# Final expert batch and closing RMSNorm: regrouped w2 loads, wider first output piece, earlier final-gain broadcast, and TensorE in the tail's manual schedule

A Trainium2 kernel in Tile, reviewed for correctness before it was run.

## The reference

~~~python
import jax, jax.numpy as jnp
from jax import lax
import numpy as np
D_MODEL = 1024
BATCH = 1
SEQ = 256
DEPTH = 1
RET_HEADS = 4
RET_DK = 256
RET_DV = 256
RET_CHUNK = 128
MLA_HEADS = 8
MLA_NOPE = 128
MLA_ROPE = 64
MLA_V = 128
MLA_Q_LORA = 384
MLA_KV_LORA = 256
ATTN_BLOCK = 128
ROPE_THETA = 10000.0
N_GROUPS = 4
EXPERTS_PER_GROUP = 8
TOP_K = 2
D_EXPERT = 256
EPS = 1e-6
RET_QK_W = RET_HEADS * RET_DK
RET_V_W = RET_HEADS * RET_DV
MLA_V_W = MLA_HEADS * MLA_V
SPLITS = [RET_QK_W, RET_QK_W, RET_V_W, RET_V_W, MLA_Q_LORA, MLA_KV_LORA, MLA_ROPE, D_MODEL, D_MODEL]
IN_W = sum(SPLITS)
kernel_name = "hybrid_retention_mla_hiermoe_adaln"
def rmsnorm(x, g):
    xf = x.astype(jnp.float32)
    y = xf * lax.rsqrt(jnp.mean(xf * xf, axis=-1, keepdims=True) + EPS)
    return (y * g.astype(jnp.float32)).astype(x.dtype)
def modulate(x, shift, scale):
    return x * (1.0 + scale) + shift
def rope_tables(pos, dim):
    inv = ROPE_THETA ** (-jnp.arange(0, dim, 2, dtype=jnp.float32) / dim)
    ang = pos[:, None] * inv[None, :]
    return jnp.cos(ang), jnp.sin(ang)
def apply_rope(x, cos, sin):
    x1, x2 = jnp.split(x.astype(jnp.float32), 2, axis=-1)
    cos = cos[None, :, None, :]
    sin = sin[None, :, None, :]
    return jnp.concatenate([x1 * cos - x2 * sin, x2 * cos + x1 * sin], axis=-1).astype(x.dtype)
def retention(q, k, v):
    b, s, h, dk = q.shape
    dv = v.shape[-1]
    c = RET_CHUNK
    n = s // c
    log_gamma = jnp.log1p(-jnp.exp2(-5.0 - jnp.arange(h, dtype=jnp.float32)))
    idx = jnp.arange(c, dtype=jnp.float32)
    rel = idx[:, None] - idx[None, :]
    decay_in = jnp.where(rel[None] >= 0, jnp.exp(log_gamma[:, None, None] * jnp.maximum(rel, 0.0)[None]), 0.0)
    xi = jnp.exp(log_gamma[:, None] * (idx[None, :] + 1.0))
    zeta = jnp.exp(log_gamma[:, None] * (c - 1.0 - idx[None, :]))
    chunk_decay = jnp.exp(log_gamma * c)
    def to_chunks(t):
        return t.astype(jnp.float32).reshape(b, n, c, h, t.shape[-1]).transpose(1, 0, 2, 3, 4)
    qc = to_chunks(q)
    kc = to_chunks(k) * (dk ** -0.5)
    vc = to_chunks(v)
    def step(state, inp):
        qi, ki, vi = inp
        scores = jnp.einsum('bihd,bjhd->bhij', qi, ki) * decay_in[None]
        y = jnp.einsum('bhij,bjhe->bihe', scores, vi) + jnp.einsum('bihd,hi,bhde->bihe', qi, xi, state)
        state = state * chunk_decay[None, :, None, None] + jnp.einsum('bjhd,hj,bjhe->bhde', ki, zeta, vi)
        return state, y
    state0 = jnp.zeros((b, h, dk, dv), jnp.float32)
    _, ys = lax.scan(step, state0, (qc, kc, vc))
    return ys.transpose(1, 0, 2, 3, 4).reshape(b, s, h, dv)
def head_norm(y):
    mu = jnp.mean(y, axis=-1, keepdims=True)
    var = jnp.mean(jnp.square(y - mu), axis=-1, keepdims=True)
    return (y - mu) * lax.rsqrt(var + EPS)
def mla(c_q, c_kv, k_pe, q_norm, kv_norm, w_uq, w_ukv, cos, sin):
    b, s, _ = c_q.shape
    q = (rmsnorm(c_q, q_norm) @ w_uq).reshape(b, s, MLA_HEADS, MLA_NOPE + MLA_ROPE)
    q_nope, q_pe = q[..., :MLA_NOPE], q[..., MLA_NOPE:]
    q_pe = apply_rope(q_pe, cos, sin)
    kv = (rmsnorm(c_kv, kv_norm) @ w_ukv).reshape(b, s, MLA_HEADS, MLA_NOPE + MLA_V)
    k_nope, v = kv[..., :MLA_NOPE], kv[..., MLA_NOPE:]
    k_pe = apply_rope(k_pe[:, :, None, :], cos, sin)[:, :, 0, :]
    scale = (MLA_NOPE + MLA_ROPE) ** -0.5
    outs = []
    for blk in range(s // ATTN_BLOCK):
        lo = blk * ATTN_BLOCK
        hi = lo + ATTN_BLOCK
        scores = (jnp.einsum('bqhd,bkhd->bhqk', q_nope[:, lo:hi], k_nope[:, :hi])
                  + jnp.einsum('bqhr,bkr->bhqk', q_pe[:, lo:hi], k_pe[:, :hi])).astype(jnp.float32) * scale
        mask = (lo + jnp.arange(ATTN_BLOCK))[:, None] >= jnp.arange(hi)[None, :]
        p = jax.nn.softmax(jnp.where(mask, scores, -jnp.inf), axis=-1).astype(v.dtype)
        outs.append(jnp.einsum('bhqk,bkhd->bqhd', p, v[:, :hi]))
    return jnp.concatenate(outs, axis=1).reshape(b, s, MLA_V_W)
def token_mixer(u, w_in, w_ret_o, q_norm, kv_norm, w_uq, w_ukv, w_mla_o, w_out, ret_rope, mla_rope):
    b, s, _ = u.shape
    proj = u @ w_in
    offs = np.cumsum(SPLITS)[:-1].tolist()
    rq, rk, rv, rg, c_q, c_kv, k_pe, gate_ret, gate_mla = jnp.split(proj, offs, axis=-1)
    rq = apply_rope(rq.reshape(b, s, RET_HEADS, RET_DK), *ret_rope)
    rk = apply_rope(rk.reshape(b, s, RET_HEADS, RET_DK), *ret_rope)
    rv = rv.reshape(b, s, RET_HEADS, RET_DV)
    y_ret = head_norm(retention(rq, rk, rv)).reshape(b, s, RET_V_W).astype(u.dtype)
    y_ret = (jax.nn.silu(rg) * y_ret) @ w_ret_o
    y_mla = mla(c_q, c_kv, k_pe, q_norm, kv_norm, w_uq, w_ukv, *mla_rope) @ w_mla_o
    merged = jax.nn.sigmoid(gate_ret) * y_ret + jax.nn.sigmoid(gate_mla) * y_mla
    return merged @ w_out
def hier_moe(u, w_grp, b_grp, w_exp, b_exp, w1, w3, w2):
    b, s, d = u.shape
    t = u.reshape(-1, d)
    n_tok = t.shape[0]
    grp_logits = (t @ w_grp).astype(jnp.float32) + b_grp.astype(jnp.float32)
    grp_prob = jax.nn.softmax(grp_logits, axis=-1)
    _, g_sel = lax.top_k(grp_logits, 1)
    p_grp = jnp.take_along_axis(grp_prob, g_sel, axis=-1)
    exp_logits = ((t @ w_exp).astype(jnp.float32) + b_exp.astype(jnp.float32)).reshape(n_tok, N_GROUPS, EXPERTS_PER_GROUP)
    in_grp = jnp.take_along_axis(exp_logits, g_sel[:, :, None], axis=1)[:, 0]
    top_val, top_idx = lax.top_k(in_grp, TOP_K)
    top_w = jax.nn.softmax(top_val, axis=-1) * p_grp
    exp_w = jnp.sum(jax.nn.one_hot(top_idx, EXPERTS_PER_GROUP, dtype=jnp.float32) * top_w[..., None], axis=1)
    gate = jax.nn.one_hot(g_sel[:, 0], N_GROUPS, dtype=jnp.float32)[:, :, None] * exp_w[:, None, :]
    out = jnp.zeros_like(t)
    for gi in range(N_GROUPS):
        hid = jax.nn.silu(jnp.einsum('td,edf->tef', t, w1[gi])) * jnp.einsum('td,edf->tef', t, w3[gi])
        hid = hid * gate[:, gi, :, None].astype(hid.dtype)
        out = out + jnp.einsum('tef,efd->td', hid, w2[gi])
    return out.reshape(b, s, d)
def setup_inputs(seed: int = 0) -> dict:
    key = jax.random.key(seed)
    ks = jax.random.split(key, 24)
    L = DEPTH
    G, E, F = N_GROUPS, EXPERTS_PER_GROUP, D_EXPERT
    def nrm(k, shape, fan_in, scale=1.0):
        return jax.random.normal(k, shape, jnp.float32) * (scale * fan_in ** -0.5)
    def gain(k, shape):
        return 1.0 + 0.02 * jax.random.normal(k, shape, jnp.float32)
    return {
        "x": jax.random.normal(ks[0], (BATCH, SEQ, D_MODEL), jnp.float32),
        "c": jax.random.normal(ks[1], (BATCH, D_MODEL), jnp.float32),
        "w_ada": nrm(ks[2], (L, D_MODEL, 6 * D_MODEL), D_MODEL, 0.5),
        "b_ada": 0.02 * jax.random.normal(ks[3], (L, 6 * D_MODEL), jnp.float32),
        "norm1": gain(ks[4], (L, D_MODEL)),
        "norm2": gain(ks[5], (L, D_MODEL)),
        "w_in": nrm(ks[6], (L, D_MODEL, IN_W), D_MODEL),
        "w_ret_o": nrm(ks[7], (L, RET_V_W, D_MODEL), RET_V_W),
        "q_norm": gain(ks[8], (L, MLA_Q_LORA)),
        "kv_norm": gain(ks[9], (L, MLA_KV_LORA)),
        "w_uq": nrm(ks[10], (L, MLA_Q_LORA, MLA_HEADS * (MLA_NOPE + MLA_ROPE)), MLA_Q_LORA),
        "w_ukv": nrm(ks[11], (L, MLA_KV_LORA, MLA_HEADS * (MLA_NOPE + MLA_V)), MLA_KV_LORA),
        "w_mla_o": nrm(ks[12], (L, MLA_V_W, D_MODEL), MLA_V_W),
        "w_out": nrm(ks[13], (L, D_MODEL, D_MODEL), D_MODEL),
        "w_grp": nrm(ks[14], (L, D_MODEL, G), D_MODEL),
        "b_grp": 0.01 * jax.random.normal(ks[15], (L, G), jnp.float32),
        "w_exp": nrm(ks[16], (L, D_MODEL, G * E), D_MODEL),
        "b_exp": 0.01 * jax.random.normal(ks[17], (L, G * E), jnp.float32),
        "w1": nrm(ks[18], (L, G, E, D_MODEL, F), D_MODEL),
        "w3": nrm(ks[19], (L, G, E, D_MODEL, F), D_MODEL),
        "w2": nrm(ks[20], (L, G, E, F, D_MODEL), F),
        "final_norm": gain(ks[21], (D_MODEL,)),
    }
def reference(x, c, w_ada, b_ada, norm1, norm2, w_in, w_ret_o, q_norm, kv_norm, w_uq, w_ukv, w_mla_o, w_out,
              w_grp, b_grp, w_exp, b_exp, w1, w3, w2, final_norm):
    s = x.shape[1]
    pos = jnp.arange(s, dtype=jnp.float32)
    ret_rope = rope_tables(pos, RET_DK)
    mla_rope = rope_tables(pos, MLA_ROPE)
    c_act = jax.nn.silu(c)
    h = x
    for l in range(DEPTH):
        mod = (c_act @ w_ada[l] + b_ada[l])[:, None, :]
        sh1, sc1, g1, sh2, sc2, g2 = jnp.split(mod, 6, axis=-1)
        u = modulate(rmsnorm(h, norm1[l]), sh1, sc1)
        h = h + g1 * token_mixer(u, w_in[l], w_ret_o[l], q_norm[l], kv_norm[l], w_uq[l], w_ukv[l],
                                 w_mla_o[l], w_out[l], ret_rope, mla_rope)
        u = modulate(rmsnorm(h, norm2[l]), sh2, sc2)
        h = h + g2 * hier_moe(u, w_grp[l], b_grp[l], w_exp[l], b_exp[l], w1[l], w3[l], w2[l])
    return rmsnorm(h, final_norm)
_drawn_inputs = setup_inputs
def setup_inputs(seed=0):
    import zlib
    import numpy as np
    out = dict(_drawn_inputs(seed))
    spreads = {}
    factors = {'b_ada': 2.9,
     'norm1': 8.0,
     'norm2': 5.221,
     'q_norm': 8.0,
     'kv_norm': 8.0,
     'b_grp': 8.0,
     'b_exp': 23.635,
     'final_norm': 7.704}
    for name, (base, spread) in spreads.items():
        noise = np.random.default_rng([zlib.crc32(name.encode()), seed]).standard_normal(out[name].shape)
        drawn = base * np.exp(spread * noise) if base else spread * noise
        out[name] = __import__('jax').numpy.asarray(drawn.astype(out[name].dtype))
    for name, factor in factors.items():
        out[name] = (out[name] * factor).astype(out[name].dtype)
    return out
~~~

## The kernel before

This version passed the check below.

Parts that the change does not touch are left out, as marked.

~~~python
import math
from collections import deque
from contextlib import ExitStack
import numpy as np
import concourse.bass as bass
import concourse.tile as tile
from concourse import mybir
F32 = mybir.dt.float32
F32R = mybir.dt.float32r
BF16 = mybir.dt.bfloat16
I32 = mybir.dt.int32
AF = mybir.ActivationFunctionType
ALU = mybir.AluOpType
AX = mybir.AxisListType
PSUM = bass.MemoryType.PSUM
D = 1024
EPS = 1e-6
CAP = 32
NEG = -1e30
FILL, MARK = 3.0e38, 3.2e38
NSLOT = 27
MLA_SCALE = 192.0 ** -0.5
MARGIN = 3, 1, 0
LOOK = 2
QB = ("w1", 0), ("w3", 0), ("w3", 7)
HELD = 4
ADA = [0, 0, 0, 0, 0, 0, 0, 1, 2, 1, 0, 0, 2, 1, 2, 0, 0, 5, 0, 3, 0, 1, 0, 0, 0, 1, 4, 0, 1, 1, 2, 1, 0, 3, 1, 0, 0, 0, 0, 0, 1, 0, 1, 0, 0, 0, 0, 0, 0, 0, 0, 1]
SIDE = [0, 0, 3, 1, 1, 2, 0, 1, 0, 3, 0, 2, 1, 1, 0, 0, 1, 1, 0, 1, 1, 0, 1, 1, 0, 2, 0, 2, 1, 2, 1, 2, 1, 0, 1, 1, 2, 1, 0, 1, 3, 1, 1, 1, 1, 1, 1, 1, 1, 1, 1, 1]
ADA_LEAD = -2
XI = 46
RET_AT = 30
ATT_STEPS = ("s0",), ("s1",), ("t0",), ("o0", "t1", "s2"), ("o1", "s3"), ("t2",), ("o2", "t3"), ("o3",)
RET_STEPS = ("s0",), ("s1", "v0"), ("s2", "v1"), ("t0", "s3", "v2"), ("t1", "v3"), ("t2",), ("t3",)
# ... lines 34 to 38 left out
SCRATCH = 1024
RING = 3
CLOSE = 6
FIRST = 4
RES_AT = 1
OVER_AT = 3
PACE_AT, PACE = 19, 2
C_ID, C_IOTA, C_END = 0, 128, 160
F_DEC, F_COS, F_SIN, F_MASK, F_CC, F_SS, F_END = 0, 1024, 1280, 1536, 1664, 1792, 1920
# ... lines 48 to 77 left out
class Slots:
# ... lines 79 to 82 left out
    def alloc(self, name, dt=F32):
        assert self.left, f"no slot for {name}"
        i = self.left.popleft()
        t = self.tile(i, dt)
        self.on_event()
        return Slot(self, i, t)
    def tile(self, i, dt):
        return self.pool.tile([128, self.width], dt, name=f"{self.prefix}{i}", tag=f"{self.prefix}{i % self.n}", bufs=1)
# ... lines 91 to 93 left out
class Ring:
# ... lines 95 to 100 left out
    def alloc(self, name, dt):
# ... lines 102 to 104 left out
        return Slot(self, i, self.slots.tile(i, dt))
    def release(self, i):
        if self.open:
            self.left.append(i)
        else:
            self.slots.release(i)
    def close(self):
# ... lines 112 to 114 left out
class Loads:
    def __init__(self, slots, plan):
        self.slots, self.todo, self.there = slots, deque(), {}
        self.plan, self.log, self.now, self.held = plan, {"act": [0], "done": {}}, 0, 0
        self.inside = False
        self.margin = 0
        if plan is None:
            slots.left.extend(range(slots.n, 400))
        slots.on_event = self.event
    def add(self, key, fn):
        self.todo.append((key, fn))
    def event(self):
        if self.inside:
            return
        self.now += 1
        if self.plan is None:
            used = 400 - len(self.slots.left) - len(self.there)
            self.log["act"].append(used)
        else:
            self.pump()
    def issue(self):
        key, fn = self.todo.popleft()
        self.inside = True
        s = self.slots.alloc(f"ld_{key}")
        self.inside = False
        fn(s.t)
        self.there[key] = s
        if self.plan is not None:
            for t in range(self.now, self.plan["done"][key] + 1):
                self.plan["act"][t] += 1
    def pump(self):
        while self.todo and self.slots.left:
            key = self.todo[0][0]
            if max(self.plan["act"][self.now:self.plan["done"][key] + 1]) >= self.slots.n - self.margin:
                break
            self.issue()
    def get(self, key):
        while key not in self.there:
            self.issue()
        return self.there[key]
    def done(self, key):
        s = self.there.pop(key)
        self.log["done"][key] = self.now
        s.free()
def body(ctx, tc, A, out, plan=None):
    nc = tc.nc
    T, V, S, G, Q = nc.tensor, nc.vector, nc.scalar, nc.gpsimd, nc.sync
    st = ctx.enter_context(tc.tile_pool(name="st", bufs=1))
    sp = ctx.enter_context(tc.tile_pool(name="sp", bufs=1))
    pp = ctx.enter_context(tc.tile_pool(name="pp", bufs=1, space=PSUM))
    SL = Slots(sp, NSLOT, 2048, "s")
    PB = Slots(pp, 8, 512, "b")
    LD = Loads(SL, plan)
# ... lines 168 to 172 left out
    cst = st.tile([128, C_END], F32, name="cst")
# ... lines 174 to 178 left out
    def row_load(r0, name, n0=0, n=None):
        v = A[name].rearrange("o n -> (o n)") if len(A[name].shape) == 2 else A[name]
        n = n or v.shape[0]
        S.dma_start(rows[r0:r0 + n // 128, :], v[n0:n0 + n].rearrange("(r c) -> r c", c=128))
    row_load(0, "c")
    S.dma_start(cst, A["cst"])
    def ld_ada_early(k):
        def fn(t):
            v = t.rearrange("p (k s n) -> p k s n", k=8, s=2)
            for s in range(2):
                Q.dma_start(v[:, :, s, :], w_ada[:, :, s * 1024 + k * 128:s * 1024 + (k + 1) * 128])
        return fn
    def ld(view, src):
        def fn(t):
            n = 1
            for d in src.shape[1:]:
                n *= d
            Q.dma_start(t[:, :n].rearrange(view[0], **view[1]) if view else t[:, :n], src)
        return fn
    def ld_k(src):
        return ld(("p (k n) -> p k n", dict(k=src.shape[1])), src)
    LD.add(("ada", 0), ld_ada_early(0))
    LD.issue()
# ... lines 202 to 204 left out
    row_load(16, "b_ada", 0, 2048)
    row_load(32, "q_norm")
    row_load(35, "kv_norm")
    for k in range(8):
        if k < 7:
            LD.add(("ada", k + 1), ld_ada_early(k + 1))
        LD.add(("e0", k), ld_k(w_in[:, k:k + 1, 4096:4800]))
        LD.add(("e1", k), ld_k(w_in[:, k:k + 1, 0:512]))
    uq = A["w_uq"][0].rearrange("(k p) n -> p k n", p=128)
    ukv = A["w_ukv"][0].rearrange("(k p) n -> p k n", p=128)
    def sq(name):
        return A[name][0].rearrange("(k p) n -> p k n", p=128)
    wants = [(0.5, "fc", ld(None, A["fc"])), (0.5, "uqA", ld_k(uq[:, 0:2, 0:768])), (0.5, "uqC", ld_k(uq[:, 2:3, :])),
             (4.5, "uqB", ld_k(uq[:, 0:2, 768:1536])), (4.5, "ukv0", ld_k(ukv[:, :, 0:1024])),
             (8.5, "ukv1", ld_k(ukv[:, :, 1024:2048]))]
    i = 0
    for name, c0 in (("rq1", 512), ("rk0", 1024), ("rk1", 1536), ("rv0", 2048), ("rv1", 2560), ("rg0", 3072), ("rg1", 3584),
                     ("gr0", 4800), ("gr1", 5312), ("gm0", 5824), ("gm1", 6336), ("w_mla_o", 0), ("w_mla_o", 512),
                     ("w_ret_o", 0), ("w_ret_o", 512)):
        for half in range(2):
            src = sq(name) if name in A else w_in
            key = (name + str(c0 // 512) if name in A else name, half)
            wants.append((i - LOOK, key, ld_k(src[:, 4 * half:4 * half + 4, c0:c0 + 512])))
            i += 2
    ada_steps = [u for u, n in enumerate(ADA) for _ in range(n)]
    for i in range(16):
        part, kp = (3, 4, 2, 5)[i // 4], i % 4
        wants.append((ada_steps[9 * (i // 4) + 2 * kp] + ADA_LEAD, ("ada2", part, kp),
                      ld_k(w_ada[:, 2 * kp:2 * kp + 2, part * 1024:(part + 1) * 1024])))
    for _, key, fn in sorted(wants, key=lambda w: w[0]):
        LD.add(key, fn)
    for kp in range(4):
        LD.add(("wo", kp), ld_k(sq("w_out")[:, 2 * kp:2 * kp + 2, :]))
    def ew(name, e):
        g, i = divmod(e, 8)
        k = 8 if name != "w2" else 2
        return A[name][0, g, i].rearrange("(p k) n -> p k n", k=k)
    def ld_w2q(q):
        def fn(t):
            src = A["w2"][0, 3, 4:8, :, q * 256:(q + 1) * 256].rearrange("e (p k) n -> p k e n", k=2)
            dst = t.rearrange("p (k e n) -> p k e n", k=2, e=4)
            w = 128 if q == 3 else 256
            for n in range(0, 256, w):
                for k in range(2):
                    Q.dma_start(dst[:, k, :, n:n + w], src[:, k, :, n:n + w])
        return fn
    def ld_quarter(name, b, kp):
        src = A[name][0, b // 2, b % 2 * 4:b % 2 * 4 + 4].rearrange("e (p c k) n -> p e c (k n)", c=4, k=2)
        return ld(("p (e n) -> p e n", dict(e=4)), src[:, :, kp])
    def ld_fn(t):
        Q.dma_start(t[0:1, 1024:2048], A["final_norm"][None, :])
    for b in range(8):
        for name in ("w1", "w3"):
            for j in range(4):
                LD.add((name, 4 * b + j), ld_quarter(name, b, j) if (name, b) in QB else ld_k(ew(name, 4 * b + j)))
            if (name, b) == ("w1", 7):
                LD.add("fn", ld_fn)
        for j in range(4):
            if b < 7:
                LD.add(("w2", 4 * b + j), ld_k(ew("w2", 4 * b + j)))
    for q in range(4):
        LD.add(("w2", 28 + q), ld_w2q(q))
    cols2 = st.tile([128, 8], F32, name="n2c")
    wr = st.tile([128, 8, 36], F32, name="wr")
    brow = st.tile([1, 36], F32, name="brow")
    ident = cst[:, C_ID:C_ID + 128]
    one = st.tile([128, 1], F32, name="one")
    G.memset(one, 1.0)
    ones = one[:, 0:1].to_broadcast([128, 128])
    oneb = st.tile([128, 1], BF16, name="oneb")
    G.memset(oneb, 1.0)
    onesb = oneb[:, 0:1].to_broadcast([128, 128])
    utri = st.tile([128, 128], BF16, name="utri")
    G.affine_select(utri, onesb, pattern=[[1, 128]], compare_op=ALU.is_gt, fill=0.0, base=0, channel_multiplier=-1)
    mhalf = st.tile([128, 8], F32, name="mhalf")
    G.memset(mhalf, -0.5)
    sml = st.tile([128, 256], F32, name="sml")
    sml_n = [0]
    def small(n):
        if sml_n[0] + n > 256:
            sml_n[0] = 0
        a = sml[:, sml_n[0]:sml_n[0] + n]
        sml_n[0] += n
        return a
    def rsqrt(dst, src, scale, eps):
        n = src.shape[-1]
        t = small(n)
        V.tensor_scalar(t, src, scale, eps, op0=ALU.mult, op1=ALU.add)
        G.tensor_tensor(dst, t, mhalf[:, :n], ALU.pow)
    def copy(eng, o, i):
        if eng is S:
            S.activation(o, i, AF.Copy)
        else:
            V.tensor_copy(o, i)
    def mm3(o, l, r, start, stop):
        T.matmul(o, l[0], r[0], start=start, stop=False, skip_group_check=True)
        T.matmul(o, l[1], r[0], start=False, stop=False, skip_group_check=True)
        return T.matmul(o, l[0], r[1], start=False, stop=stop, skip_group_check=True)
    def keep_warm(n, after=None):
        pb = bank()
        with tc.issue_after(after) if after is not None else ExitStack():
            for _ in range(n):
                T.matmul(pb.t, onesb, oneb[:, 0:1].to_broadcast([128, 512]), start=True, stop=True)
# ... lines 308 to 322 left out
    def freed_as_read(name):
        return lambda i: hl_act[name][i // 2].free() if i % 2 else None
    shc = st.tile([128, 8], F32, name="shc")
    acl = st.tile([128, 8], F32, name="acl")
    def ada_mm(k, pa):
        ev = ev_s.t[:, 256 * (k % 2):256 * (k % 2 + 1)]
        t = LD.get(("ada", k)).t.rearrange("p (k n) -> p k n", k=8)
        for j in range(8):
            i = T.matmul(pa.t[32 * (j % 4):32 * (j % 4) + 32, :256], csb[:, j, :], t[:, j, :], start=j < 4, stop=j >= 4,
                         skip_group_check=True, tile_position=(0, 32 * (j % 4)))
        LD.done(("ada", k))
        V.tensor_copy(ev, pa.t[:, :256])
        return ev, i.ins
# ... lines 336 to 341 left out
    def mod_of(k, pa, ev):
        for i in range(2):
            T.transpose(pa.t[:, 256 + i * 128:256 + (i + 1) * 128], ev[:, i * 128:(i + 1) * 128], ident)
        sc = small(2)
        V.tensor_reduce(sc, pa.t[:, 256:512].rearrange("p (i j r) -> p i j r", i=2, j=4)[:, :, :, 0], AX.X, ALU.add)
        V.scalar_tensor_tensor(acl[:, k:k + 1], sc[:, 1:2], bsc1[:, k:k + 1], colt[:, 8 + k:9 + k], op0=ALU.add,
                               op1=ALU.mult)
        V.tensor_add(shc[:, k:k + 1], sc[:, 0:1], colt[:, 16 + k:17 + k])
        pa.free()
    def u_of(k, px):
        last_u[0] = S.activation(uf[:, k, :], px.t[:, 0:256], AF.Identity, bias=shc[:, k:k + 1], scale=acl[:, k:k + 1]).ins
        hi, lo = hi_lo("u", k)
        S.activation(hi, uf[:, k, :], AF.Copy)
        V.tensor_tensor(lo, uf[:, k, :], hi, ALU.subtract)
        px.free()
    u_blk = blk_of("u")
    def split(src, n):
        s = ring.alloc("hl", F32R)
        k = src.shape[1]
        hi = s.t[:, :k * n].rearrange("p (k n) -> p k n", k=k)
        lo = s.t[:, 1024:1024 + k * n].rearrange("p (k n) -> p k n", k=k)
        S.activation(hi, src, AF.Copy)
        V.tensor_tensor(lo, src, hi, ALU.subtract)
        return s, hi, lo
    def early_w(k):
        e0 = LD.get(("e0", k)).t[:, :704].rearrange("p (k n) -> p k n", k=1)
        return e0[:, :, 0:352], e0[:, :, 352:704]
    start = ExitStack()
    start.enter_context(tc.manual_schedule(engines={T.engine, V.engine, S.engine}))
    colt = st.tile([128, 40], F32, name="colt")
    cs = st.tile([128, 8], F32, name="cs")
    G.memset(csb, 0.0)
    pb = bank()
    T.transpose(pb.t[:, :8], rows[:8, :], cst[:8, C_ID:C_ID + 8])
    th = small(8)
    S.activation(th, pb.t[:, 0:8], AF.Tanh, scale=0.5)
    V.tensor_scalar(th, th, 0.5, 0.5, op0=ALU.mult, op1=ALU.add)
    V.tensor_mul(cs, th, pb.t[:, 0:8])
# ... lines 380 to 385 left out
    bsc1 = st.tile([128, 8], F32, name="bsc1")
# ... lines 387 to 389 left out
    keep_warm(WARM0[1])
    ss = small(4).rearrange("p (b h) -> p b h", b=2)
    for b in range(2):
        S.activation(xh[:, b, 0:512], x[:, b, 0:512], AF.Square, accum_out=ss[:, b, 0:1])
        V.scalar_tensor_tensor(xh[:, b, 512:1024], x[:, b, 512:1024], 1.0, x[:, b, 512:1024], op0=ALU.mult, op1=ALU.mult,
                               accum_out=ss[:, b, 1:2])
    rst = small(2)
    V.tensor_reduce(rst, ss, AX.X, ALU.add)
    rsqrt(rst, rst, 1.0 / D, EPS)
    mod_of(0, pa0, ev0)
    def scaled(b, c0, c1):
        if b:
            V.tensor_scalar(xh[:, 1, c0:c1], x[:, 1, c0:c1], rst[:, 1:2], None, op0=ALU.mult)
        else:
            S.activation(xh[:, 0, c0:c1], x[:, 0, c0:c1], AF.Copy, scale=rst[:, 0:1])
    scaled(0, 0, 128)
    scaled(1, 0, 128)
# ... lines 407 to 425 left out
    for k in range(8):
        hl = hl0 if k == 0 else []
        for w in early_w(k)[len(hl):]:
            hl.append(split(w, 352))
        LD.done(("e0", k))
        hl.append(split(LD.get(("e1", k)).t[:, :512].rearrange("p (k n) -> p k n", k=1), 512))
        LD.done(("e1", k))
        if 0 < k < 7:
            px, pa = x_turned(k + 1), bank()
            ev = ada_mm(k + 1, pa)[0]
        for n in range(2):
# ... lines 437 to 440 left out
            if (n, k) == (0, 0):
                start.close()
                early = ExitStack()
                early.enter_context(tc.manual_schedule(engines={T.engine}))
                px = x_turned(1)
            if n == (k == 0) and k < 7:
# ... lines 447 to 460 left out
    def weights(key, half, kp, w):
        t = LD.get((key, half)).t[:, :4 * w].rearrange("p (k n) -> p k n", k=4)
        r = split(t[:, 2 * kp:2 * kp + 2, :], w)
        if kp == 1:
            LD.done((key, half))
        return r
    def tok_units(key, w, act, post, last=None):
# ... lines 468 to 525 left out
    def tabs():
        if "fc" not in fcs:
            fcs["fc"] = LD.get("fc").t
        return fcs["fc"]
    def rope_post(kind, first):
# ... lines 531 to 542 left out
    def v_post(n):
        def post(b, acc):
            if "v" not in qk:
                qk["v"] = SL.alloc("rv")
            S.activation(qk["v"].t[:, b * 1024 + n * 512:b * 1024 + (n + 1) * 512], acc, AF.Copy)
        return post
    def silu_post(n):
# ... lines 550 to 567 left out
    mact = blk_of("m")
    def act_split(name, i, src):
        if i % 2 == 0:
            hl_act.setdefault(name, []).append(SL.alloc(name, F32R))
# ... lines 572 to 600 left out
    def mla_prep():
# ... lines 602 to 751 left out
        def att_scores(pr):
# ... lines 753 to 764 left out
            P = [probs(pr, i) for i in range(2)]
# ... lines 766 to 782 left out
        def att_turn(pr):
            for i in range(2):
                P = probs(pr, i)
# ... lines 786 to 863 left out
    a2c = st.tile([128, 8], F32, name="a2c")
    s2c = st.tile([128, 8], F32, name="s2c")
    r0 = st.tile([128, 36], F32, name="r0")
# ... lines 867 to 999 left out
    for i, u in enumerate(units):
        if i == RET_AT:
            ret_it[0] = retention()
        if i == XI:
            hp_s = SL.alloc("hp")
            hp = hp_s.t.rearrange("p (b k q) -> p b k q", b=2, k=8)
            for b in range(2):
                S.activation(hp[:, b], x[:, b, :].rearrange("p (q k) -> p k q", k=8), AF.Copy)
            x_s.free()
        if i == i_o:
# ... lines 1010 to 1035 left out
    rs2 = st.tile([128, 6], F32, name="rs2")
    rstd2, ss2 = rs2[:, 0:2], rs2[:, 2:6]
    Lg = st.tile([128, 2, 43], F32, name="Lg")
    Gt = st.tile([128, 2, 32], F32, name="Gt")
    Mb = st.tile([128, 2, 32], BF16, name="Mb")
    rk1 = st.tile([128, 2, 32], F32, name="rk1")
    rt_t = st.tile([128, 2, 128], F32, name="rt")
# ... lines 1043 to 1046 left out
    def wout_tail(b, i):
        kp, n = divmod(8 - HELD + i, 2)
        s, hi, lo = wo_last[i].hl
        g = 2 if (b, i) == (1, HELD - 1) else 1
        for j in range(g):
            c = slice(j * 8 // g, (j + 1) * 8 // g)
# ... lines 1053 to 1057 left out
    def h_of(b):
        for n in range(2):
            o = hp[:, b, :, n * 64:(n + 1) * 64]
            a = oacc[n][b].t.rearrange("p (q k) -> p k q", k=8)
            g = 2 if (b, n) == (1, 1) else 1
            for j in range(g):
                c = slice(j * 8 // g, (j + 1) * 8 // g)
                V.tensor_add(o[:, c, :], a[:, c, :], o[:, c, :])
            S.activation(oacc[n][b].t.rearrange("p (k q) -> p k q", k=8), hp[:, b, :, n * 64:(n + 1) * 64],
                         AF.Square, scale=1.0 / 32, accum_out=ss2[:, 2 * b + n:2 * b + n + 1])
            oacc[n][b].free()
    def h_rstd(b):
# ... lines 1070 to 1085 left out
    def route(b):
        R = rt_t[:, b, :]
# ... lines 1088 to 1091 left out
        V.scalar_tensor_tensor(t32.rearrange("p (g e) -> p g e", g=4),
                               gr[:, 7:11][:, :, None].to_broadcast([128, 4, 8]), MARK,
                               Lg[:, b, 11:43].rearrange("p (g e) -> p g e", g=4), op0=ALU.is_equal, op1=ALU.mult)
        V.tensor_reduce(exx[:, 0:8], t32.rearrange("p (g e) -> p e g", g=4), AX.X, ALU.add)
        V.max(e8, exx)
        V.tensor_scalar(ohg, gr[:, 7:11], MARK, None, op0=ALU.is_equal)
# ... lines 1098 to 1101 left out
    def gates(b):
        R = rt_t[:, b, :]
        g8, e8, er, ohg, ing = R[:, 0:8], R[:, 20:28], R[:, 28:42], R[:, 74:78], R[:, 78:86]
        c, e4, t8, w8 = R[:, 92:96], R[:, 96:100], R[:, 100:108], R[:, 108:116]
        V.tensor_scalar(c[:, 0:1], g8[:, 7:8], -1.0, None, op0=ALU.mult)
        S.activation(e4, Lg[:, b, 7:11], AF.Exp, bias=c[:, 0:1], accum_out=c[:, 1:2])
        V.tensor_sub(c[:, 2:3], e8[:, 7:8], e8[:, 6:7])
        S.activation(c[:, 2:3], c[:, 2:3], AF.Exp)
# ... lines 1110 to 1126 left out
    S01 = st.tile([128, 2, 4, 32], F32, name="S01")
    Sr = sml.rearrange("p (b s) -> p b s", b=2)
    GT = rt_t.rearrange("p b n -> p (b n)")
# ... lines 1130 to 1142 left out
    def gather_out(pg, us):
# ... lines 1144 to 1146 left out
        for k4 in range(2):
# ... lines 1148 to 1150 left out
            for kk in range(4):
                k = 4 * k4 + kk
                o, p_ = ug[:, k, :], pb.t[:, kk * 128:(kk + 1) * 128]
                if kk % 2:
                    i = V.tensor_scalar(o, p_, a2c[:, k:k + 1], s2c[:, k:k + 1], op0=ALU.mult, op1=ALU.add)
                else:
                    S.activation(o, p_, AF.Identity, bias=s2c[:, k:k + 1], scale=a2c[:, k:k + 1])
            pb.free()
        return i
# ... lines 1160 to 1163 left out
    def first_out(pg, ks):
        for k in ks:
            o, p_ = ug[:, k, :], pg[k % 4].t[:, k // 4 * 128:k // 4 * 128 + 128]
            if k % 2:
                i = V.tensor_scalar(o, p_, a2c[:, k:k + 1], s2c[:, k:k + 1], op0=ALU.mult, op1=ALU.add)
            else:
                S.activation(o, p_, AF.Identity, bias=s2c[:, k:k + 1], scale=a2c[:, k:k + 1])
            if k > 3:
                pg[k % 4].free()
# ... lines 1173 to 1180 left out
    def hidden_mm(bt, m, ks):
        name = ("w1", "w3")[m]
        ph = ph_of[m]
        cut = (name, bt) in QB
        for k in ks:
            c = k // 2 if cut else 0
            for j in range(4):
                if cut:
                    w = LD.get((name, 4 * bt + c)).t.rearrange("p (e k n) -> p e k n", e=4, k=2)[:, j, k % 2, :]
                else:
                    w = LD.get((name, 4 * bt + j)).t.rearrange("p (k n) -> p k n", k=8)[:, k, :]
                i = T.matmul(ph.t[32 * j:32 * j + 32, 0:256], ug[:, k, 32 * j:32 * j + 32], w,
                             start=k == 0, stop=k == 7, skip_group_check=True, tile_position=(0, 32 * j))
            if cut and k % 2:
                LD.done((name, 4 * bt + c))
            if cut and bt == 7 and k % 2:
                keep_warm(WARM7[m], i.ins)
        return i
    router = ExitStack()
    router.enter_context(tc.manual_schedule(engines={T.engine, V.engine}))
    for i in range(HELD):
        wout_tail(0, i)
# ... lines 1203 to 1210 left out
    wout_tail(1, 3)
    hl_act["m"][1].free()
    h_of(1)
    ranks(0)
    rows_of(g2b, g2b, (0,))
    h_turned(1, 2)
    onehot(0, 0)
    h_rstd(1)
    logits(1)
    pg = [bank() for _ in range(4)]
    ph_of[:] = bank(), bank()
    first_mm(pg, 0)
    route(1)
    keep_warm(WARM2)
    ranks(1)
    onehot(0, 1)
    rows_of(g2b, g2b, (1,))
    keep_warm(WARM3)
    first_mm(pg, 1, range(FIRST))
    first_out(pg, range(FIRST))
    hidden_mm(0, 0, range(2))
    first_mm(pg, 1, range(FIRST, 8))
    last_v = first_out(pg, range(FIRST, 8)).ins
    router.close()
    cnt = st.tile([1, 2], F32, name="cnt")
    cnti = st.tile([1, 1], I32, name="cnti")
    def combine_weights(bt):
        e4 = slice(4 * bt, 4 * bt + 4)
        pb = bank()
        for b in range(2):
            V.tensor_tensor(S01[:, b], S01[:, b], Gt[:, b, e4][:, :, None].to_broadcast([128, 4, 32]), ALU.mult)
            T.transpose(pb.t[:, b * 128:(b + 1) * 128], S01[:, b].rearrange("p e s -> p (e s)"), ident)
        S.activation(GT, pb.t[:, 0:256], AF.Copy)
        pb.free()
    last = [None]
    def hidden(bt):
        if bt:
            ph_of[:] = bank(), bank()
        p1, p3 = ph_of
        if bt == 7:
            fn_t = LD.get("fn").t
            for n in range(2):
                pb = bank()
                T.matmul(pb.t, ones[0:1, :], fn_t[0:1, 1024 + n * 512:1536 + n * 512], start=True, stop=True)
                copy((S, V)[n], fn_t[:, n * 512:(n + 1) * 512], pb.t)
                pb.free()
        for m, name in enumerate(("w1", "w3")):
            i = hidden_mm(bt, m, range(2 if (bt, m) == (0, 0) else 0, 8))
            last[0] = i.ins
            if (name, bt) not in QB:
                for j in range(4):
                    LD.done((name, 4 * bt + j))
            if m == 0:
                S.activation(ht, p1.t[:, 0:256], AF.Tanh, scale=0.5)
                V.scalar_tensor_tensor(ht, ht, 1.0, p1.t[:, 0:256], op0=ALU.add, op1=ALU.mult)
                p1.free()
        if bt == 0:
            with tc.issue_after(last[0]), tc.issue_after(last_v):
                for b in range(2):
                    gates(b)
                pb = bank()
                for b in range(2):
                    T.matmul(pb.t[0:1, 0:32], onesb[:, 0:1], Mb[:, b, :], start=b == 0, stop=b == 1, skip_group_check=True)
                V.tensor_reduce(cnt[:, 0:1], pb.t[0:1, 0:32], AX.X, ALU.max)
                V.tensor_copy(cnti, cnt[:, 0:1])
                pb.free()
            combine_weights(0)
        if bt == 7:
            keep_warm(WARM7[2], last[0])
        V.tensor_mul(ht, ht, p3.t[:, 0:256])
        p3.free()
        pb = bank()
        for k in range(2):
            i = T.transpose(pb.t[:, k * 128:(k + 1) * 128], ht[:, k::2], ident)
        if bt == 7:
            keep_warm(WARM7[3], i.ins)
        S.activation(ht, pb.t[:, 0:256], AF.Copy)
        pb.free()
        return ht.rearrange("p (k s) -> p k s", k=2)
    def expert_out(bt, hdT):
        py = [bank() for _ in range(2)]
        ts = [LD.get(("w2", 4 * bt + j)).t.rearrange("p (k n) -> p k n", k=2) for j in range(4)]
        for n in range(2):
            for k in range(2):
                for j in range(4):
                    T.matmul(py[n].t[32 * j:32 * j + 32, :], hdT[:, k, 32 * j:32 * j + 32],
                             ts[j][:, k, n * 512:(n + 1) * 512], start=k == 0, stop=k == 1, skip_group_check=True,
                             tile_position=(0, 32 * j))
            V.tensor_mul(y[:, n * 512:(n + 1) * 512], py[n].t, g2b[:, n * 512:(n + 1) * 512])
            py[n].free()
        for j in range(4):
            LD.done(("w2", 4 * bt + j))
        for b in range(2):
            for n in range(2):
                T.matmul(fin[2 * b + n].t, GT[:, b * 128:(b + 1) * 128], y[:, n * 512:(n + 1) * 512], start=bt == 0,
                         stop=bt == 7, skip_group_check=True)
    def overflow():
        f_s = {n: SL.alloc("f_" + n) for n in ("x2", "u2", "ov", "w1", "w3", "w2", "hid")}
        Gov, Gsh = (f_s["hid"].t[:, i:i + 64].rearrange("p (b e) -> p b e", b=2) for i in (1536, 1600))
        many = nc.values_load(cnti[0:1, 0:1], min_val=0, max_val=256)
        with tc.If(many > CAP):
# ... lines 1312 to 1318 left out
            for k2 in range(4):
# ... lines 1320 to 1323 left out
                for kk in range(2):
                    k = 2 * k2 + kk
                    S.activation(u2[:, k, :], pb.t[:, kk * 256:(kk + 1) * 256], AF.Identity, bias=s2c[:, k:k + 1],
                                 scale=a2c[:, k:k + 1])
                pb.free()
            wv = {n: f_s[n].t.rearrange("p (k n) -> p k n", k=8 if n != "w2" else 2) for n in ("w1", "w3", "w2")}
            ft, fh = f_s["hid"].t[:, 0:512], f_s["hid"].t[:, 512:1024].rearrange("p (f t) -> p f t", f=2)
            fy = f_s["hid"].t[:, 1024:1536]
            with tc.For_i(0, 32, 1) as e:
                for n in ("w1", "w3", "w2"):
                    src = A[n][0].rearrange("g i (p k) n -> (g i) p k n", p=128)
                    Q.dma_start(wv[n], src[bass.ds(e, 1)].rearrange("o p k n -> (o p) k n"))
                ph = [bank(), bank()]
                for m, n in enumerate(("w1", "w3")):
                    for f in range(2):
                        for k in range(8):
                            T.matmul(ph[m].t[:, f * 256:(f + 1) * 256], wv[n][:, k, f::2], u2[:, k, :], start=k == 0,
                                     stop=k == 7, skip_group_check=True)
                S.activation(ft, ph[0].t, AF.Tanh, scale=0.5)
                V.scalar_tensor_tensor(ft, ft, 1.0, ph[0].t, op0=ALU.add, op1=ALU.mult)
                V.tensor_mul(fh.rearrange("p f t -> p (f t)"), ft, ph[1].t)
                for pb in ph:
                    pb.free()
                for b in range(2):
                    for n in range(2):
                        pb = bank()
                        for f in range(2):
                            T.matmul(pb.t, fh[:, f, b * 128:(b + 1) * 128], wv["w2"][:, f, n * 512:(n + 1) * 512],
                                     start=f == 0, stop=f == 1)
                        V.tensor_mul(fy, pb.t, g2b[:, n * 512:(n + 1) * 512])
                        pb.free()
                        o = ov[:, b, n * 512:(n + 1) * 512]
                        V.scalar_tensor_tensor(o, fy, Gov[:, b, 0:1], o, op0=ALU.mult, op1=ALU.add)
                V.tensor_copy(Gsh[:, :, 0:31], Gov[:, :, 1:32])
                V.tensor_copy(Gov[:, :, 0:31], Gsh[:, :, 0:31])
            for b in range(2):
                for n in range(2):
                    T.matmul(fin[2 * b + n].t, ident, ov[:, b, n * 512:(n + 1) * 512], start=False, stop=False,
                             skip_group_check=True)
        for s in f_s.values():
            s.free()
    for bt in range(8):
        if bt:
            combine_weights(bt)
        hdT = hidden(bt)
        if bt == 7:
            o_s = SL.alloc("out")
        if bt == 0:
            fin = [bank("fin") for _ in range(4)]
            y_s = SL.alloc("y")
            y = y_s.t[:, 0:1024]
        if bt < 7:
            gather(bt + 1)
            expert_out(bt, hdT)
        if bt == RES_AT:
            for b in range(2):
                for n in range(2):
                    f = fin[2 * b + n].t.rearrange("p (q k) -> p k q", k=8)
                    V.tensor_add(f, f, hp[:, b, :, n * 64:(n + 1) * 64])
        if bt == OVER_AT:
            overflow()
    o = o_s.t.rearrange("p (b n) -> p b n", b=2)
    ssf = small(8).rearrange("p (b q) -> p b q", b=2)
    s3, tf, rf = small(2), small(2), small(2)
    fnb = LD.get("fn").t[:, 0:1024]
    sq = LD.get("fn").t[:, 1024:1280]
    cut = [0, 256, 512, 768, 896, 1024]
    piece = [slice(c, e) for c, e in zip(cut, cut[1:])]
    fp = [[fin[2 * b + c // 512].t[:, c % 512:c % 512 + e - c] for c, e in zip(cut, cut[1:])] for b in range(2)]
    py = [None] * 5
    def last_mm(q, ks=(0, 1)):
        py[q] = py[q] or bank()
        w = cut[q + 1] - cut[q]
        c = cut[q] % 256
        t = LD.get(("w2", 28 + min(q, 3))).t.rearrange("p (k e n) -> p k e n", k=2, e=4)
        for k in ks:
            for j in range(4):
                T.matmul(py[q].t[32 * j:32 * j + 32, 0:w], hdT[:, k, 32 * j:32 * j + 32], t[:, k, j, c:c + w], start=k == 0,
                         stop=k == 1, skip_group_check=True, tile_position=(0, 32 * j))
        if ks[-1] == 1:
            V.tensor_mul(y[:, piece[q]], py[q].t[:, 0:w], g2b[:, piece[q]])
            py[q].free()
            if q != 3:
                LD.done(("w2", 28 + min(q, 3)))
    def last_sum(q):
        for b in range(2):
            T.matmul(fp[b][q], GT[:, b * 128:(b + 1) * 128], y[:, piece[q]], start=False, stop=True, skip_group_check=True)
            if q != 3:
                f = fp[b][q] if q < 3 else fin[2 * b + 1].t[:, 256:512]
                S.activation(sq, f, AF.Square, accum_out=ssf[:, b, min(q, 3):min(q, 3) + 1])
    def last_gain(q):
        for b in range(2):
            V.tensor_mul(o[:, b, piece[q]], fp[b][q], fnb[:, piece[q]])
    tail = ExitStack()
    tail.enter_context(tc.manual_schedule(engines={V.engine, S.engine, G.engine}))
    last_mm(0)
    last_mm(1)
    last_sum(0)
    last_sum(1)
    last_mm(2)
    last_gain(0)
    last_gain(1)
    last_mm(3)
    last_sum(2)
    last_mm(4, (0,))
    last_sum(3)
    last_mm(4, (1,))
    V.tensor_reduce(s3, ssf[:, :, 0:3], AX.X, ALU.add)
    V.tensor_scalar(s3, s3, 1.0 / D, EPS, op0=ALU.mult, op1=ALU.add)
    last_sum(4)
    for b in range(2):
        V.scalar_tensor_tensor(tf[:, b:b + 1], ssf[:, b, 3:4], 1.0 / D, s3[:, b:b + 1], op0=ALU.mult, op1=ALU.add)
        G.tensor_tensor(rf[:, b:b + 1], tf[:, b:b + 1], mhalf[:, 0:1], ALU.pow)
    for b in range(2):
        r = rf[:, b:b + 1]
        m = 512 if b else 256
        S.activation(o[:, b, 0:m], o[:, b, 0:m], AF.Copy, scale=r)
        if b == 0:
            V.tensor_scalar(o[:, b, m:512], o[:, b, m:512], r, None, op0=ALU.mult)
        Q.dma_start(out[0, b * 128:(b + 1) * 128, 0:512], o[:, b, 0:512])
        V.scalar_tensor_tensor(o[:, b, 512:1024], fin[2 * b + 1].t, r, fnb[:, 512:1024], op0=ALU.mult, op1=ALU.mult)
        Q.dma_start(out[0, b * 128:(b + 1) * 128, 512:1024], o[:, b, 512:1024])
    tail.close()
    LD.done("fn")
    if plan is None:
        raise Planned(LD.log)
_INS = ["x", "c", "w_ada", "b_ada", "norm1", "norm2", "w_in", "w_ret_o", "q_norm", "kv_norm", "w_uq", "w_ukv",
        "w_mla_o", "w_out", "w_grp", "b_grp", "w_exp", "b_exp", "w1", "w3", "w2", "final_norm"]
_OUTS = [((1, 256, 1024), "float32")]
def build(arrays, plan):
    import concourse.bacc as _bacc
    nc = _bacc.Bacc("TRN2", target_bir_lowering=False, num_devices=1, dynamic_dma_scratch_size=SCRATCH)
    A = {name: nc.dram_tensor(f"in_{name}", a.shape, mybir.dt.from_np(a.dtype), kind="ExternalInput").ap()
         for name, a in arrays.items()}
    out = nc.dram_tensor("out_0", _OUTS[0][0], F32, kind="ExternalOutput").ap()
    with tile.TileContext(nc) as tc:
        with ExitStack() as ctx:
            body(ctx, tc, A, out, plan)
    return nc
def program(arrays):
    try:
        build(arrays, None)
    except Planned as e:
        plan = e.args[0]
    return build(arrays, plan)
def kernel(**inputs):
    from concourse.bass_utils import run_bass_kernel_spmd as _run
    cst, fc = const_tables()
    arrays = {n: np.ascontiguousarray(inputs[n]) for n in _INS}
    arrays.update(cst=cst, fc=fc)
    nc = program(arrays)
    r = _run(nc, [{f"in_{n}": a for n, a in arrays.items()}], core_ids=[0])
    return r.results[0]["out_0"]
~~~

## The change

The change shortens the end of the kernel. The first 512 output columns of the last expert batch become one piece, fed by two w2 loads split by contraction half, so that each is one DMA with 2 KiB runs. The final_norm row is loaded and broadcast one batch earlier, which takes that work out of batch 7. The tail is reordered with TensorE under the manual schedule, and each 128-token block of the result leaves in one DMA.

~~~diff
--- before.py
+++ after.py
@@ -240,8 +240,12 @@
         k = 8 if name != "w2" else 2
         return A[name][0, g, i].rearrange("(p k) n -> p k n", k=k)
     def ld_w2q(q):
         def fn(t):
+            if q < 2:
+                src = A["w2"][0, 3, 4:8, :, 0:512].rearrange("e (p k) n -> p k e n", k=2)
+                Q.dma_start(t.rearrange("p (e n) -> p e n", e=4), src[:, q])
+                return
             src = A["w2"][0, 3, 4:8, :, q * 256:(q + 1) * 256].rearrange("e (p k) n -> p k e n", k=2)
             dst = t.rearrange("p (k e n) -> p k e n", k=2, e=4)
             w = 128 if q == 3 else 256
             for n in range(0, 256, w):
@@ -253,13 +257,13 @@
         return ld(("p (e n) -> p e n", dict(e=4)), src[:, :, kp])
     def ld_fn(t):
         Q.dma_start(t[0:1, 1024:2048], A["final_norm"][None, :])
     for b in range(8):
+        if b == 6:
+            LD.add("fn", ld_fn)
         for name in ("w1", "w3"):
             for j in range(4):
                 LD.add((name, 4 * b + j), ld_quarter(name, b, j) if (name, b) in QB else ld_k(ew(name, 4 * b + j)))
-            if (name, b) == ("w1", 7):
-                LD.add("fn", ld_fn)
         for j in range(4):
             if b < 7:
                 LD.add(("w2", 4 * b + j), ld_k(ew("w2", 4 * b + j)))
     for q in range(4):
@@ -1246,9 +1250,9 @@
     def hidden(bt):
         if bt:
             ph_of[:] = bank(), bank()
         p1, p3 = ph_of
-        if bt == 7:
+        if bt == 6:
             fn_t = LD.get("fn").t
             for n in range(2):
                 pb = bank()
                 T.matmul(pb.t, ones[0:1, :], fn_t[0:1, 1024 + n * 512:1536 + n * 512], start=True, stop=True)
@@ -1382,68 +1386,64 @@
                     V.tensor_add(f, f, hp[:, b, :, n * 64:(n + 1) * 64])
         if bt == OVER_AT:
             overflow()
     o = o_s.t.rearrange("p (b n) -> p b n", b=2)
-    ssf = small(8).rearrange("p (b q) -> p b q", b=2)
+    ssf = small(6).rearrange("p (b q) -> p b q", b=2)
     s3, tf, rf = small(2), small(2), small(2)
     fnb = LD.get("fn").t[:, 0:1024]
-    sq = LD.get("fn").t[:, 1024:1280]
-    cut = [0, 256, 512, 768, 896, 1024]
+    sq = LD.get("fn").t[:, 1024:1536]
+    cut = [0, 512, 768, 896, 1024]
     piece = [slice(c, e) for c, e in zip(cut, cut[1:])]
     fp = [[fin[2 * b + c // 512].t[:, c % 512:c % 512 + e - c] for c, e in zip(cut, cut[1:])] for b in range(2)]
-    py = [None] * 5
+    py = [None] * 4
     def last_mm(q, ks=(0, 1)):
         py[q] = py[q] or bank()
         w = cut[q + 1] - cut[q]
-        c = cut[q] % 256
-        t = LD.get(("w2", 28 + min(q, 3))).t.rearrange("p (k e n) -> p k e n", k=2, e=4)
         for k in ks:
+            if q == 0:
+                t = LD.get(("w2", 28 + k)).t.rearrange("p (e n) -> p e n", e=4)
+            else:
+                c = cut[q] % 256
+                t = LD.get(("w2", 29 + min(q, 2))).t.rearrange("p (k e n) -> p k e n", k=2, e=4)[:, k, :, c:c + w]
             for j in range(4):
-                T.matmul(py[q].t[32 * j:32 * j + 32, 0:w], hdT[:, k, 32 * j:32 * j + 32], t[:, k, j, c:c + w], start=k == 0,
+                T.matmul(py[q].t[32 * j:32 * j + 32, 0:w], hdT[:, k, 32 * j:32 * j + 32], t[:, j, :], start=k == 0,
                          stop=k == 1, skip_group_check=True, tile_position=(0, 32 * j))
+            if q == 0:
+                LD.done(("w2", 28 + k))
         if ks[-1] == 1:
             V.tensor_mul(y[:, piece[q]], py[q].t[:, 0:w], g2b[:, piece[q]])
             py[q].free()
-            if q != 3:
-                LD.done(("w2", 28 + min(q, 3)))
+            if q in (1, 3):
+                LD.done(("w2", 29 + min(q, 2)))
     def last_sum(q):
         for b in range(2):
             T.matmul(fp[b][q], GT[:, b * 128:(b + 1) * 128], y[:, piece[q]], start=False, stop=True, skip_group_check=True)
-            if q != 3:
-                f = fp[b][q] if q < 3 else fin[2 * b + 1].t[:, 256:512]
-                S.activation(sq, f, AF.Square, accum_out=ssf[:, b, min(q, 3):min(q, 3) + 1])
-    def last_gain(q):
-        for b in range(2):
-            V.tensor_mul(o[:, b, piece[q]], fp[b][q], fnb[:, piece[q]])
+            if q != 2:
+                f, w = (fp[b][q], cut[q + 1] - cut[q]) if q < 2 else (fin[2 * b + 1].t[:, 256:512], 256)
+                S.activation(sq[:, 0:w], f, AF.Square, accum_out=ssf[:, b, min(q, 2):min(q, 2) + 1])
     tail = ExitStack()
-    tail.enter_context(tc.manual_schedule(engines={V.engine, S.engine, G.engine}))
+    tail.enter_context(tc.manual_schedule(engines={T.engine, V.engine, S.engine, G.engine}))
     last_mm(0)
+    last_sum(0)
     last_mm(1)
-    last_sum(0)
+    last_mm(2)
     last_sum(1)
-    last_mm(2)
-    last_gain(0)
-    last_gain(1)
-    last_mm(3)
+    last_mm(3, (0,))
     last_sum(2)
-    last_mm(4, (0,))
+    for b in range(2):
+        V.tensor_mul(o[:, b, piece[0]], fp[b][0], fnb[:, piece[0]])
+    last_mm(3, (1,))
     last_sum(3)
-    last_mm(4, (1,))
-    V.tensor_reduce(s3, ssf[:, :, 0:3], AX.X, ALU.add)
+    V.tensor_reduce(s3, ssf[:, :, 0:2], AX.X, ALU.add)
     V.tensor_scalar(s3, s3, 1.0 / D, EPS, op0=ALU.mult, op1=ALU.add)
-    last_sum(4)
     for b in range(2):
-        V.scalar_tensor_tensor(tf[:, b:b + 1], ssf[:, b, 3:4], 1.0 / D, s3[:, b:b + 1], op0=ALU.mult, op1=ALU.add)
+        V.scalar_tensor_tensor(tf[:, b:b + 1], ssf[:, b, 2:3], 1.0 / D, s3[:, b:b + 1], op0=ALU.mult, op1=ALU.add)
         G.tensor_tensor(rf[:, b:b + 1], tf[:, b:b + 1], mhalf[:, 0:1], ALU.pow)
     for b in range(2):
         r = rf[:, b:b + 1]
-        m = 512 if b else 256
-        S.activation(o[:, b, 0:m], o[:, b, 0:m], AF.Copy, scale=r)
-        if b == 0:
-            V.tensor_scalar(o[:, b, m:512], o[:, b, m:512], r, None, op0=ALU.mult)
-        Q.dma_start(out[0, b * 128:(b + 1) * 128, 0:512], o[:, b, 0:512])
+        S.activation(o[:, b, 0:512], o[:, b, 0:512], AF.Copy, scale=r)
         V.scalar_tensor_tensor(o[:, b, 512:1024], fin[2 * b + 1].t, r, fnb[:, 512:1024], op0=ALU.mult, op1=ALU.mult)
-        Q.dma_start(out[0, b * 128:(b + 1) * 128, 512:1024], o[:, b, 512:1024])
+        Q.dma_start(out[0, b * 128:(b + 1) * 128, :], o[:, b, :])
     tail.close()
     LD.done("fn")
     if plan is None:
         raise Planned(LD.log)
~~~

## The check

The check is the build for the chip, then a run in the instruction-level simulator with its race detector on. The run must end, and the outputs must be finite and agree with the reference within bounds. The ways it can end:

A. it passes
B. a data race: two accesses to the same memory (SBUF, PSUM or DRAM) that nothing orders, a PSUM bank conflict among them
C. a semaphore race: a wait that different increments can meet, or an increment or clear that is not ordered with a wait and can change what the wait sees
D. deadlock or hang: instructions wait on each other for ever, whether the build finds the cycle, the simulator stops, or the run times out
E. NaN or inf turns up in an output or on the way
F. wrong values: finite, but they differ from the reference by more than the check allows
G. a read of memory that was never written or still holds another tile's data, or an access out of bounds
H. the build refuses the kernel: no space, an operand or instruction that the hardware rules do not allow, or a check of the builder such as low-precision accumulation
I. the chip stops the program with an error

## The review, before the run

**w2 loads against use.** For `q < 2`, `src[:, q]` has shape (128, 4, 512) and fills `t.rearrange("p (e n) -> p e n", e=4)`, which is 4·512 = 2048 elements, the whole slot. Row f of w2 is 2p+k, and `hdT[:, k]` comes from `ht[:, k::2]`, so key `28 + k` carries the half that `last_mm(0)` multiplies by `hdT[:, k]`.

For q=1, `cut` is 512, c=0, w=256 and the key is 30, which holds columns 512–767. For q=2 and q=3 the key is 31 with c=0 and c=128 and w=128, which covers 768–895 and 896–1023. These are the columns the untouched branch loads for q=2 and q=3.

Each key is retired exactly once: 28 and 29 inside the k loop after their matmuls, 30 at q=1, 31 at q=3. `plan["done"]` therefore has an entry for every load.

**Slots.** "fn" is now queued ahead of batch 6's w1 and is live to the end. `hidden(6)` gets it before any batch-6 weight, and every earlier queue entry has been consumed by then, so the FIFO `get` pulls nothing early in the planning pass.

In the planned pass, 24 loads of batches 4 and 5 stand ahead of it. The overflow at bt=3 takes 7 of the 27 slots, so "fn" cannot be resident there. At the end of batch 6 it costs one slot beside about 12 to 16 weight tiles and a few work tiles. `pump` charges it over its whole life, so `SL.alloc("out")` keeps its place.

**PSUM banks.** In `hidden(6)`, `fin` holds 4 banks, `ph_of` 2 and the broadcast 1, so 7 of 8. In the tail, `fin` holds 4 and `py` has 4 entries, each freed after its multiply.

**PSUM accumulation.** `py[q]` starts at k=0 in each of four separate quadrants and adds at k=1. The split `last_mm(3, (0,))` / `(1,)` has only `fin` writes in between, in other banks. The Trainium skill's PSUM page says a starting matmul clears the written bits of its bank in the quadrants it writes, so no `fin` sum is lost. `fin` always uses `start=False` here.

**Bank sharing.** `fin[2b+1]` is read by the Square of piece 1 while pieces 2 and 3 are still to be written. Tile orders accesses to the same bank, and program order is acyclic: matmul, Square, matmul, matmul, Square.

**Manual order.** This is the place that deserves the least trust, because TensorE is now pinned too. T runs mm0, sum0, mm1, mm2, sum1, mm3 (k=0), sum2, mm3 (k=1), sum3. Every sum waits for a `V.tensor_mul` into `y` that stands earlier in V's order. V's `o` multiplies wait for sum0 and the broadcast gain. S's Squares stand behind their own sums. Each edge points backwards in program order, so no cycle forms. No `py` bank is reused within the tail either, because four free banks serve four allocations.

**fn tile reuse.** `sq` is now `[1024:1536]`, over the raw row in partition 0. Its last reader is the broadcast matmul in `hidden(6)`, tracked on the same tile. `fnb` is columns 0:1024, all written by the two copies.

**Statistics.** `ssf` is 2×3. Entry 0 covers columns 0–511, entry 1 covers 512–767, and entry 2 covers 768–1023 after sum3. `s3` reduces entries 0 and 1 and adds EPS; `tf` adds entry 2. Every column counts once. `small(6)` plus three pairs is 12 columns, and a wrap at 256 harms nothing still live.

**Output.** `o[:, b, 0:512]` is gained by V and scaled by S; `o[:, b, 512:1024]` is written by one V instruction. The single DMA follows both writers on a tracked tile. The V instructions take one PSUM tensor each, within the limit the skill's PSUM page states.

**Numerics.** The same fp32 products are summed in slightly larger groups.

Chances: A 91%, B 1%, C 1%, D 3%, E 0.5%, F 1.5%, G 0.5%, H 1%, I 0.5%.

Forecast: A.

## The result

The version passed the check. It also gave the right result on a Trainium2 chip.

## Which parts matter

Each of these was run through the same check:

- the change without its part at lines 244 to 244 (from `src = A["w2"][0, 3, 4:8, :, q * 256:(q + 1) * 256].rearrange("e (p k) `) of the kernel before: gave wrong values ("output 0 (1, 256, 1024): relative error 3.209e-01 (under 2e-2 is asked for); farthest at (0, 218, 148): -10.024728775024414 for 67.33680725097656")
- the change without its part at lines 1411 to 1445 (from `if q != 3:`) of the kernel before: was refused by the build ("AssertionError: activation free size mismatch: AP[0] has 512 elements per partition, AP[1] has 256 elements per partition /   line 1474, in program: build(arrays, None) /   line 1470, in build: body(ctx, tc, A, out, plan)")

## Why

**New loads against their reader.** `src[:, q]` puts one contraction half of columns 0–511 into each of keys 28 and 29. `last_mm(0)` reads it back through `LD.get(("w2", 28 + k)).t.rearrange("p (e n) -> p e n", e=4)`. Loader and reader must change together.

The first reduced run shows this. With the old loader kept, the check gave "relative error 3.209e-01". Both layouts fill 2048 columns, so nothing refuses the mix.

The old tile holds offset k·1024 + e·256 + n. The new view takes expert j, column c from offset j·512 + c. For key 28, j=0 and c=300, that is offset 300, which in the old layout is k=0, expert 1, column 44. For j=2 the offsets start at 1024, the other contraction half. The farthest element shown, column 148, lies in the affected piece.

**Square scratch.** `sq` is now 512 wide and the pieces differ in width, so the output is cut to size: `S.activation(sq[:, 0:w], f, AF.Square, ...)`. The second reduced run restored the old Square lines of `last_sum` and the old tail, its order, engine set, statistics and output included. The old order reaches `last_sum(1)`, where `f` is 256 wide and `sq` 512. The build, in its planning pass, stopped with "activation free size mismatch: AP[0] has 512 elements per partition, AP[1] has 256 elements per partition". That run ended there, so it says nothing about the rest of the part it removed.

**Statistics.** `ssf` has three entries per block: piece 0, piece 1, and columns 768–1023 read from `fin[2 * b + 1].t[:, 256:512]` after both narrow sums. `s3` reduces entries 0 and 1, and `tf` adds `ssf[:, b, 2:3]`. Leaving the index 3 there would address past a three-entry row (not run).

**Pinned TensorE.** `engines={T.engine, V.engine, S.engine, G.engine}` makes program order binding on T. The order is mm0, sum0, mm1, mm2, sum1, mm3 (k=0), sum2, mm3 (k=1), sum3.

Each sum reads a `y` piece whose `V.tensor_mul` stands earlier in the code. The `o` multiplies on V stand after sum0. All waits point backwards, so there is no cycle. A `last_sum(q)` written before the `last_mm(q)` that makes its `y` piece would break the arithmetic (not run).

**PSUM.** The four `fin` banks and the four `py` banks make eight. The tail's `fin` matmuls use `start=False`, and only `py` banks are started afresh. Between the two halves of piece 3, T writes only `fin`, in other banks.

**Gain row.** `LD.add("fn", ld_fn)` moved ahead of batch 6's weights, and its `get` moved to `bt == 6`. In the queue's order nothing stands between the finished batch 5 and "fn". The raw row at columns 1024–2047 is read by the broadcast matmuls in `hidden(6)`. `sq` overwrites columns 1024–1535 only in the tail, on the same tracked tile.

**Weight release.** `LD.done(("w2", 28 + k))` follows the matmuls that read the key. Keys 30 and 31 are retired at q=1 and q=3, so each is retired once.

**What is not settled.** No run isolates the "fn" move or the pinning of TensorE. They are carried by the full pass and by the code. Slot counts beside "fn" depend on lines left out. Nothing shown measures whether the tail became faster.

## On a chip

The version gave the right result on a Trainium2 chip, so correctness there rests on that run and not on the simulator alone. Speed is not shown by anything above. The Trainium skill's PSUM page states that the hardware does not arbitrate two engines on one bank and quadrant, so the `fin[2 * b + 1]` bank, shared by T, S and V, depends on the ordering that Tile emits.

## The review in hindsight

The forecast of a pass was right. The deciding steps were matching loader to reader ("key `28 + k` carries the half that `last_mm(0)` multiplies by `hdT[:, k]`") and walking T's pinned order ("Each edge points backwards in program order"). The first reduced run confirms that the former carries the result.

Three gaps did no harm here. "a wrap at 256 harms nothing still live" was stated without mentioning that `Sr = sml.rearrange("p (b s) -> p b s", b=2)` aliases the whole of `sml`; the change makes the demand smaller, 12 columns in place of 14. The review also never mentioned the cut `sq[:, 0:w]`, which is the line whose absence the build refused. The slot estimate "about 12 to 16 weight tiles" was not counted out.

## What to carry to other kernels

When a load's layout is changed and the tile's total size stays the same, check the flat offset of a few elements in the loader against the same elements in the reader's view. A mismatch can build and give finite wrong numbers, as the first reduced run showed. When pieces become unequal in width, check that every shared scratch output is cut to the width of each piece, since the build refuses an activation whose output and input differ in elements per partition.
